# A change to a kernel

A Trainium2 kernel in raw Bass. Each change is traced through the code before it is run; then its result is given, and at the end why.

## The inputs

From the reference program:

~~~python
D_MODEL = 1024
BATCH = 1
SEQ = 1024
DEPTH = 1
DEC_BATCH = 1
DEC_SEQ = 32
PAST_LEN = 512
CHUNK = 64
NORM_EPS = 1e-6
ML_HEADS = 4
ML_HEAD_DIM = 128
ML_WIDTH = ML_HEADS * ML_HEAD_DIM
SWA_HEADS = 8
SWA_KV_HEADS = 2
SWA_GROUP = SWA_HEADS // SWA_KV_HEADS
SWA_HEAD_DIM = 64
SWA_WIDTH = SWA_HEADS * SWA_HEAD_DIM
SWA_KV_WIDTH = SWA_KV_HEADS * SWA_HEAD_DIM
WINDOW = 128
WINDOW_CHUNKS = WINDOW // CHUNK
ROPE_THETA = 500000.0
ROPE_DIM = SWA_HEAD_DIM // 4
MIX_WIDTH = ML_WIDTH + SWA_WIDTH
IN_SPLITS = (ML_WIDTH, 2 * ML_WIDTH, 3 * ML_WIDTH, 4 * ML_WIDTH, 4 * ML_WIDTH + ML_HEADS, 4 * ML_WIDTH + 2 * ML_HEADS, 4 * ML_WIDTH + 2 * ML_HEADS + SWA_WIDTH, 4 * ML_WIDTH + 2 * ML_HEADS + SWA_WIDTH + SWA_KV_WIDTH)
IN_COLS = 4 * ML_WIDTH + 2 * ML_HEADS + SWA_WIDTH + 2 * SWA_KV_WIDTH
PEER_HEADS = 8
N_KEYS = 128
N_EXPERTS = N_KEYS * N_KEYS
PEER_TOPK = 16
PEER_KEY_DIM = 256
PEER_HALF = PEER_KEY_DIM // 2
PEER_BLOCK = 128
~~~

The reference program's inputs, by name, type and shape:

~~~text
x_prompt: float32 [1, 1024, 1024]
x_sample: float32 [1, 32, 1024]
cache_swa_k: float32 [1, 1, 128, 2, 64]
cache_swa_v: float32 [1, 1, 128, 2, 64]
state_mlstm_c: float32 [1, 1, 4, 128, 128]
state_mlstm_n: float32 [1, 1, 4, 128]
state_mlstm_m: float32 [1, 1, 4]
norm_mix_w: float32 [1, 1024]
w_in: float32 [1, 1024, 2824]
mlstm_if_bias: float32 [1, 8]
mlstm_norm_w: float32 [1, 512]
swa_sinks: float32 [1, 8]
w_out: float32 [1, 1024, 1024]
norm_ffn_w: float32 [1, 1024]
peer_w_q: float32 [1, 1024, 2048]
peer_sub_keys_1: float32 [1, 128, 128]
peer_sub_keys_2: float32 [1, 128, 128]
peer_u: float32 [1, 16384, 1024]
peer_v: float32 [1, 16384, 1024]
norm_final_w: float32 [1024]
~~~

## The kernel

This version passes the check below. Parts that the changes do not touch are left out, as marked.

~~~python
from contextlib import ExitStack
import concourse.bass as bass
import numpy as np
from concourse import mybir
F32 = mybir.dt.float32
U32 = mybir.dt.uint32
I32 = mybir.dt.int32
ALU = mybir.AluOpType
ACT = mybir.ActivationFunctionType
AX = mybir.AxisListType
P = 128
D = 1024
DC = D // P
# ... lines 14 to 25 left out
PH, NK, TOPK = 8, 128, 16
QC = 2 * PH
EPS = 1e-6
BIG = 1e30
LOW = -3.0e38
TILES = 1 + SEQ // P
SAMPLE = TILES - 1
OFF_Q, OFF_K, OFF_O = 0, MW, 2 * MW
OFF_G = 3 * MW
OFF_SQ = OFF_G + 2 * MH
OFF_SK = OFF_SQ + QH * HD
OFF_SV = OFF_SK + KVH * HD
PJ = OFF_SV + KVH * HD
# ... lines 39 to 46 stand in the diff
ORDER = [0, 1, 2, 3, 5, 6, 7, SAMPLE, FIRST]
AT_S, AT_LAST = TILES - 2, TILES - 1
CHUNKS_AGAIN = [2, 5, 0, 1, 3, 4]
JOB_AT = [0, 4, 8, 12, 14]
PERIOD = 18
JOBS = len(JOB_AT)
TRANSPOSE_AT = {AGAIN - 1: FIRST, AGAIN + 2: FIRST + 1, AGAIN + 6: FIRST + 2, AGAIN + 10: FIRST + 3, AGAIN + 12: FIRST + 4}
RMS_AT = {AGAIN - 1: FIRST, AGAIN + 1: FIRST + 1, AGAIN + 5: FIRST + 2, AGAIN + 9: FIRST + 3, AGAIN + 11: FIRST + 4}
HT_AT = {AGAIN - 1: FIRST, AGAIN + 2: FIRST + 1, AGAIN + 6: FIRST + 2, AGAIN + 10: FIRST + 3, AGAIN + 12: FIRST + 4}
JOB_ACT = {0: 3, 1: 7, 2: 11, 3: 13, 4: 17}
SUM_PE, SUM_ACT = 14, 15
NORM_AT = {t + 2: m for t, m in RMS_AT.items()}
PE_AT = [("qk_transpose", 0, 5), ("gate_sums", 0, 11), ("spread_max", 0, 15), ("products", 0, 21), ("outer", 0, 25),
# ... lines 60 to 102 left out
def job_copied(q):
    p, i = divmod(q, JOBS)
# ... lines 105 to 123 left out
def program(nc, x_prompt, x_sample, cache_k, cache_v, st_c, st_n, st_m, norm_mix_w, w_in, if_bias, mnorm_w, sinks,
            w_out, norm_ffn_w, w_q, keys_1, keys_2, peer_u, peer_v, norm_final_w, rot_tab,
            y, kp, vp, cp, np_, mp, ks, vs, cs, ns, ms):
    xp_d = x_prompt.rearrange("a s d -> (a s) d")
    xs_d = x_sample.rearrange("a s d -> (a s) d")
    u_d = peer_u.rearrange("a e d -> (a e) d")
    v_d = peer_v.rearrange("a e d -> (a e) d")
    proj_d = nc.dram_tensor("proj_scratch", (TILES * P, COLS), F32, kind="Internal").ap()
    def x_rows(m):
        return xs_d if m == SAMPLE else xp_d[m * P:(m + 1) * P, :]
    def row0(m):
        return 0 if m == SAMPLE else (m + 1) * P
    with ExitStack() as ctx:
        def sb(name, shape, dt=F32):
            return ctx.enter_context(nc.sbuf_tensor(name, shape, dt))
        def sem(name):
# ... lines 140 to 148 stand in the diff
        reg = sb("reg", [P, 2052])
        qkT = reg[:, 0:1024].rearrange("p (h t) -> p h t", h=8)
        junk = reg[:, 512:1024].rearrange("p (h e) -> p h e", h=MH)
        dT = reg[:, 1024:1536].rearrange("p (h t) -> p h t", h=MH)
        num = reg[:, 1536:2052].rearrange("p (h e) -> p h e", h=MH)
        rows = reg[0:MH, 1536:1920].rearrange("p (a t) -> p a t", a=3)
        rt = reg[:, 1024:1024 + 4 * (QH + KVH) * ROT].rearrange("p (i h r) -> p i h r", i=4, r=ROT)
        qr = reg[:, 0:512].rearrange("p (j g d) -> p j g d", j=GRP, g=KVH)
        qTs = reg[:, 512:1024].rearrange("p (j t) -> p j t", j=GRP)
# ... lines 158 to 163 stand in the diff
        ct = sb("ct", [P, MH, 129])
        mb = sb("mb", [P, MH])
        mrow = sb("mrow", [MH, 1])
        ktw = sb("ktw", [P, 2 * P])
        vprev = sb("vprev", [P, P])
        sc = sb("sc", [P, QC, NK])
        rot = sb("rot", [P, 2 * ROT])
        g8 = sb("g8", [P, 8])
        gab = sb("gab", [P, 3, MH])
        lf = sb("lf", [P, 2, MH])
        acol = sb("acol", [P, MH])
        bsum = sb("bsum", [P, 8])
        ea = sb("ea", [P, 12])
# ... lines 177 to 181 left out
        nmw = sb("nmw", [P, DC])
# ... lines 183 to 197 left out
        wk = sb("wk", [P, 2, TOPK, SUB])
        part = sb("part", [P, 512])
# ... lines 200 to 202 left out
        rept = sb("rept", [P, SUB])
# ... lines 204 to 211 left out
        ffw = sb("ffw", [SUB + DC, P])
        kT = sb("kT", [P, 2, NK])
        epsc = sb("epsc", [P, 1])
        x1 = [ring[:, b, :] for b in range(2)]
        tail = DC * COLS
        hT1 = [a.rearrange("p (k t) -> p k t", k=DC) for a in (ring[:, 2, :], weights[:, tail:tail + D], ch[1][:, :], xt[1][:, :])]
        wout_first = [ring[:, 4 + 4 * b:8 + 4 * b, :].rearrange("p a d -> p (a d)").rearrange("p (k c) -> p k c", k=DC) for b in range(2)]
        wq_first = [ring[:, 4 + 2 * b:6 + 2 * b, :].rearrange("p a d -> p (a d)").rearrange("p (k c) -> p k c", k=DC) for b in range(4)]
        room = weights[:, DC * D + 2 * PH * 2 * NK:]
        wpiece = [room[:, 2048 * b:2048 * (b + 1)].rearrange("p (k c) -> p k c", k=4) for b in range(3)]
        hT1_again = [a.rearrange("p (k t) -> p k t", k=DC) for a in
                     (reg[:, 0:1024], room[:, 6144:7168], room[:, 7168:8192], room[:, 9216:9472], room[:, 8192:9216])]
        po_again = [room[:, 9472:9984], room[:, 9984:10496]]
        x1_again = [reg[:, 1024:2048], room[:, 10496:11520]]
# ... lines 226 to 232 stand in the diff
        nm8 = ch[1][0:DC, 3 * P:4 * P]
        mx = ctx.enter_context(nc.psum_tensor("mx", [P, 4, 512], F32))
        h2p = ctx.enter_context(nc.psum_tensor("h2p", [P, D], F32))
        acc = ctx.enter_context(nc.psum_tensor("acc", [P, D], F32))
        pbank = [acc[:, c % 2 * 512:c % 2 * 512 + PC[c][1]] for c in range(NC_)]
        unit_bank = [acc[:, 0:512], acc[:, 512:1024]]
        bcol, blast = mx[:, 0, 0:4], mx[:, 0, 4:8]
        gcol, glast = mx[:, 0, 8:12], mx[:, 0, 12:16]
        brow, arow = mx[0:MH, 0, 16:144], mx[0:MH, 0, 144:272]
        const_in, pool_const, const_ready = sem("const_in"), sem("pool_const"), sem("const_ready")
        nmw_in, keys_landed, nmw_transposed, nmw_ready = sem("nmw_in"), sem("keys_landed"), sem("nmw_transposed"), sem("nmw_ready")
        win_in, x1_in, x1_again_in = [sem(f"win_in{c}") for c in range(NC_)], [sem("x1_in0"), sem("x1_in1")], [sem("x1_again_in0"), sem("x1_again_in1")]
        rms1_ready, rinv1_ready, h1_transposed = sem("rms1_ready"), sem("rinv1_ready"), sem("h1_transposed")
        hT1_act, hT1_dve, chunk_ready = sem("hT1_act"), sem("hT1_dve"), sem("chunk_ready")
# ... lines 247 to 252 stand in the diff
        gates_ready, softplus_ready, lf_ready = sem("gates_ready"), sem("softplus_ready"), sem("lf_ready")
        qk_transposed, mqT_ready, mkT_ready = sem("qk_transposed"), sem("mqT_ready"), sem("mkT_ready")
        sums_ready, qk_ready, grow_ready = sem("sums_ready"), sem("qk_ready"), sem("grow_ready")
        gb_ready, dT_ready, exparg_ready, ex_ready = sem("gb_ready"), sem("dT_ready"), sem("exparg_ready"), sem("ex_ready")
        wT_ready, num_ready, inter_ready = sem("wT_ready"), sem("num_ready"), sem("inter_ready")
        den_ready, dc_ready, state_ready, mrms_ready = sem("den_ready"), sem("dc_ready"), sem("state_ready"), sem("mrms_ready")
        rope_ready, qr_ready, swa_transposed = sem("rope_ready"), sem("qr_ready"), sem("swa_transposed")
        sqT_ready, skT_ready, swa_scored = sem("sqT_ready"), sem("skT_ready"), sem("swa_scored")
        smarg_ready, probs_ready, probs_transposed = sem("smarg_ready"), sem("probs_ready"), sem("probs_transposed")
        pT_act, pT_dve, attn_ready, cat_ready = sem("pT_act"), sem("pT_dve"), sem("attn_ready"), sem("cat_ready")
        rows_transposed, t8_act, t8_dve = sem("rows_transposed"), sem("t8_act"), sem("t8_dve")
        mixed_ready, x2_ready, rms2_ready, h2_ready = sem("mixed_ready"), sem("x2_ready"), sem("rms2_ready"), sem("h2_ready")
        query_ready, qT_ready, keys_scored, sc_ready = sem("query_ready"), sem("qT_ready"), sem("keys_scored"), sem("sc_ready")
        stashed, summed, half_used = sem("stashed"), sem("summed"), sem("half_used")
        wpiece_in, po_again_out = [sem(f"wpiece_in{i}") for i in range(3)], [sem("po_again_out0"), sem("po_again_out1")]
        topk_done, h2p_set = sem("topk_done"), sem("h2p_set")
        u_in = [sem(f"u_in{i}") for i in range(NU)]
        v_in = [sem(f"v_in{i}") for i in range(NV)]
        u_free, v_free = sem("u_free"), sem("v_free")
        exp_ready, dots_done, gelu_ready, wk_ready = sem("exp_ready"), sem("dots_done"), sem("gelu_ready"), sem("wk_ready")
        part_ready, sub_ready, sub_out = sem("part_ready"), sem("sub_ready"), sem("sub_out")
        yrms_ready, y_ready, y_out = sem("yrms_ready"), sem("y_ready"), sem("y_out")
        fiw_set = sem("fiw_set")
        wout_first_in, wq_first_in = [sem(f"wout_first_in{i}") for i in range(2)], [sem(f"wq_first_in{i}") for i in range(4)]
        first_used, first_scored, first_kept = sem("first_used"), sem("first_scored"), sem("first_kept")
        outs_done, st_ready, st_copied, st_out = sem("outs_done"), sem("st_ready"), sem("st_copied"), sem("st_out")
        def copy_probs(eng, half, n):
            copy = eng.copy if half == 0 else eng.tensor_copy
            src = mx[:, 2 * half:2 * half + 2, :].rearrange("p b (h w t) -> p (b h) w t", h=2, w=2)
            dst = pT[:, 4 * half:4 * half + 4, :, :]
# ... lines 283 to 286 left out
        def _(sp):
# ... lines 288 to 299 left out
            def load_piece(i):
                c0, w = PC[CHUNKS_AGAIN[i // 2]]
                k0 = i % 2 * 4 * P
                sp.dma_start(wpiece[i % 3][:, :, 0:w], w_in[0, k0:k0 + 4 * P, c0:c0 + w].rearrange("(k p) c -> p k c", p=P)).then_inc(wpiece_in[i % 3], 16)
# ... lines 304 to 308 left out
            def load_p(m):
# ... lines 310 to 316 left out
                sp.dma_start(pj[0:n, 0:OFF_O], proj_d[r:r + n, 0:2 * MW]).then_inc(p_in, 16)
                sp.dma_start(vx[0:n, :, 0:MD], proj_d[r:r + n, 2 * MW:3 * MW].rearrange("t (h e) -> t h e", h=MH)).then_inc(p_in, 16)
                sp.dma_start(pj[0:n, OFF_O:PJ], proj_d[r:r + n, 3 * MW:COLS]).then_inc(p_in, 16)
# ... lines 320 to 328 left out
            def store_state(c, n_, m_, count):
                sp.wait_ge(st_copied, count)
                sp.dma_start(c[0, 0].rearrange("h e d -> e h d"), ch[count - 1][:, 0:MW].rearrange("e (h d) -> e h d", h=MH)).then_inc(st_out, 16)
                sp.dma_start(n_[0, 0], ch[count - 1][0:MH, 512:640]).then_inc(st_out, 16)
                sp.dma_start(m_[0, 0].rearrange("(h a) -> h a", a=1), mrow[:, :]).then_inc(st_out, 16)
            def store_unit(n):
                c, m = UNITS[n]
                sp.wait_ge(chunk_dve if n % 2 else chunk_act, 3 + n // 2 + 1)
                (c0, w), b = PC[c], UNIT_PO[n]
                sp.dma_start(proj_d[row0(m):row0(m) + P, c0:c0 + w], po[b][:, 0:w]).then_inc(proj_out[b], 16)
            def load_win(c):
                c0, w = PC[c]
                sp.dma_start(win_s[c], w_in[0, :, c0:c0 + w].rearrange("(k p) c -> p k c", p=P)).then_inc(win_in[c], 16)
            def load_wq(k):
                sp.dma_start(wq_s[:, k:k + 2, :], w_q[0, k * P:(k + 2) * P, :].rearrange("(k p) c -> p k c", p=P)).then_inc(wq_in, 16)
            def load_wout_first(b):
                sp.dma_start(wout_first[b], w_out[0, :, b * 512:b * 512 + 512].rearrange("(k p) c -> p k c", p=P)).then_inc(wout_first_in[b], 16)
# ... lines 346 to 353 stand in the diff
                    load_piece(i)
                load_x1_again(FIRST + 1)
                load_p(FIRST)
                load_piece(2)
                for p in range(NC_):
                    for i in range(JOBS - 1):
                        if p == 0 and i < 3:
                            load_x1_again(FIRST + 2 + i)
                        store_again(p, i)
                    if p + 1 < NC_:
                        sp.wait_ge(half_used, p + 1)
                        load_piece(2 * p + 3)
                    sp.wait_ge(chunk_ready, NC_ * FIRST + JOBS * (p + 1))
# ... lines 367 to 383 left out
            sp.dma_start(ffw[0:DC, :], norm_ffn_w[0].rearrange("(k c) -> k c", c=P)).then_inc(const_in, 16)
            sp.dma_start(ffw[SUB:SUB + DC, :], norm_final_w.rearrange("(k c) -> k c", c=P)).then_inc(const_in, 16)
# ... lines 386 to 404 left out
            sp.wait_ge(mixed_ready, 1)
# ... lines 406 to 414 left out
            sp.wait_ge(query_ready, 2)
            load_wq_first(7)
            for n in range(BEHIND + 1, BEHIND + 3):
                store_unit(n)
            for b in range(10):
                sp.wait_ge(proj_out[b], stored(b, BEHIND + 3))
            load_p(1)
            for n in range(BEHIND + 3, len(UNITS)):
                store_unit(n)
                if UNITS[n][1] == FIRST - 1:
                    sp.wait_ge(chunk_ready, NC_ + n + 1)
                    load_wq(2 * (UNITS[n][0] - 2))
# ... lines 427 to 432 stand in the diff
                if m == SAMPLE:
                    sp.wait_ge(rope_ready, SAMPLE)
                    sp.dma_start(kp[0, 0].rearrange("s g d -> s (g d)"), pj[:, OFF_SK:OFF_SV]).then_inc(outs_done, 16)
                    sp.dma_start(vp[0, 0].rearrange("s g d -> s (g d)"), pj[:, OFF_SV:PJ]).then_inc(outs_done, 16)
                    store_state(cp, np_, mp, 1)
                    sp.wait_ge(st_out, 16 * 3)
                    sp.dma_start(ch[0][:, 0:MW].rearrange("e (h d) -> e h d", h=MH), st_c[0, 0].rearrange("h e d -> e h d")).then_inc(state_in, 16)
                    sp.dma_start(ch[0][0:MH, 512:640], st_n[0, 0]).then_inc(state_in, 16)
                    sp.dma_start(ch[0][:, 640:768], cache_k[0, 0].rearrange("s g d -> s (g d)")).then_inc(state_in, 16)
                    sp.dma_start(vprev[:, :], cache_v[0, 0].rearrange("s g d -> s (g d)")).then_inc(state_in, 16)
                    sp.dma_start(mb[:, :], st_m[0, 0].partition_broadcast(P)).then_inc(state_in, 16)
# ... lines 444 to 449 stand in the diff
            sp.dma_start(ks[0, 0, WIN - DEC:WIN].rearrange("s g d -> s (g d)"), pj[0:DEC, OFF_SK:OFF_SV]).then_inc(outs_done, 16)
            sp.dma_start(vs[0, 0, WIN - DEC:WIN].rearrange("s g d -> s (g d)"), pj[0:DEC, OFF_SV:PJ]).then_inc(outs_done, 16)
            store_state(cs, ns, ms, 2)
            store_y(TILES - 2)
            store_y(TILES - 1)
            sp.wait_ge(st_out, 16 * 6)
            sp.wait_ge(outs_done, 16 * 6)
            sp.wait_ge(y_out, 16 * TILES)
        @block.gpsimd
        def _(pool):
            for t, v in ((ident, 0.0), (triu, 1.0), (dmask, 0.0), (ones, 1.0), (wmask, 0.0), (ea, 0.0)):
                pool.memset(t[:], v)
            pool.iota(iota_i[:, :], [[1, TOPK]], base=0, channel_multiplier=0)
            pool.drain()
            pool.affine_select(out=ident[:, :], in_=ident[:, :], compare_op=ALU.not_equal, fill=1.0, base=0,
                               pattern=[[-1, P]], channel_multiplier=1)
            for t, fill in ((triu, 0.0), (dmask, BIG)):
                pool.affine_select(out=t[:, :], in_=t[:, :], compare_op=ALU.is_ge, fill=fill, base=0,
                                   pattern=[[1, P]], channel_multiplier=-1)
            pool.memset(wmask[:, 0:2], -BIG)
            pool.memset(wmask[0:CHUNK, 3:4], -BIG)
            pool.drain().then_inc(pool_const, 1)
            def gather_u(g, k):
                n = TOPK * g + k
                if k == 0:
# ... lines 475 to 492 stand in the diff
            for g in range(GROUPS):
                for k in range(TOPK):
                    if g + 1 < GROUPS:
                        gather_u(g + 1, k)
                    gather_v(g, k)
        @block.scalar
        def _(act):
            S = nc.scalar
            def rms1(m):
                a, b = m if m < FIRST else m - FIRST, m % 2
                if m < FIRST:
                    act.wait_ge(x1_in[b], 16 * (m // 2 + 1))
# ... lines 505 to 514 left out
                S.activation(nr1[:, a, 1:2], nr1[:, a, 0:1], ACT.Sqrt, scale=1.0 / D, bias=epsc[:, 0:1])
                act.drain().then_inc(rms1_ready, 1)
            def hT1_copy(m):
# ... lines 518 to 520 left out
                to, src = (hT1[m], h2p[:, 0:512]) if m < FIRST else (hT1_again[m - FIRST], mx[:, 0, :])
# ... lines 522 to 547 left out
            def sum_copy(p):
# ... lines 549 to 551 left out
                S.copy(po_again[1][0:SUB, 0:w], mx[0:SUB, 1, 0:w])
                act.drain().then_inc(chunk_act, 1)
            def unit_copy(n):
# ... lines 555 to 559 left out
                S.activation(po[b][:, 0:PC[c][1]], unit_bank[n % 2][:, 0:PC[c][1]], ACT.Copy, scale=nr1[:, m, 2:3])
# ... lines 561 to 578 left out
            def copy_state_out(count):
                act.wait_ge(st_ready, count)
                S.copy(ch[count - 1][:, 0:MW], mx[:, 0, :])
                S.copy(ch[count - 1][0:MH, 512:640], mx[0:MH, 1, 0:P])
                act.drain().then_inc(st_copied, 1)
            def mix(s, i, m):
# ... lines 585 to 609 left out
                elif s == "squares":
# ... lines 611 to 615 left out
                    S.activation(pj[0:n, OFF_O:OFF_G], pj[0:n, OFF_O:OFF_G], ACT.Sigmoid)
                    act.drain().then_inc(mrms_ready, 1)
                elif s == "order_heads":
                    act.wait_ge(rope_ready, m + 1)
                    S.activation(qr[0:n], pj[0:n, OFF_SQ:OFF_SK].rearrange("p (g j d) -> p j g d", g=KVH, j=GRP), ACT.Copy, scale=HD ** -0.5)
# ... lines 621 to 637 left out
                elif s in ("cat_copy", "h2_copy"):
                    second = int(s == "h2_copy")
                    act.wait_ge(rows_transposed, 2 * m + 1 + second)
                    S.copy(t8[:, 4:8, 0:n], mx[:, 1, :].rearrange("p (k t) -> p k t", k=4)[:, :, 0:n])
                    act.drain().then_inc(t8_act, 1)
                elif s == "norm_root":
                    act.wait_ge(x2_ready, m + 1)
                    S.activation(ch[m % 2][0:n, :], xt[m % 2][0:n, :], ACT.Square, accum_out=nr[0:n, 0:1])
                    act.drain()
                    S.activation(nr[0:n, 1:2], nr[0:n, 0:1], ACT.Sqrt, scale=1.0 / D, bias=epsc[0:n, 0:1])
                    act.drain().then_inc(rms2_ready, 1)
                elif s == "query_copy" and m == SAMPLE:
# ... lines 650 to 653 left out
                    elif i == 2:
                        act.wait_ge(query_ready, 4 * m + 2)
                        S.copy(qT[:, :, 0:n].rearrange("p (b c) t -> p b c t", b=4), mx[:, :, 0:4 * SUB].rearrange("p b (c t) -> p b c t", c=4))
# ... lines 657 to 691 left out
            def gather_parts(q):
                s = q % 4
                other = slice((s + 2) % 4 * SUB, (s + 2) % 4 * SUB + SUB)
# ... lines 695 to 698 left out
                S.copy(part[other, :], acc[other, 512:])
                act.drain().then_inc(part_ready, 1)
            def square_rows(q):
                m, s = q // 4, q % 4
                act.wait_ge(sub_out, q + 1)
                if s == 3 or m == SAMPLE:
# ... lines 705 to 707 left out
                    S.activation(part[0:n, :], xt[m % 2][0:n, 0:512], ACT.Square, scale=D ** -0.5, accum_out=yr[0:n, 0:1])
                    act.drain()
                    S.activation(yr[0:n, 3:4], yr[0:n, 0:1], ACT.Identity, bias=epsc[0:n, 0:1])
                    S.activation(part[0:n, :], xt[m % 2][0:n, 512:], ACT.Square, scale=D ** -0.5, accum_out=yr[0:n, 4:5])
# ... lines 712 to 763 left out
        def _(dve):
# ... lines 765 to 770 left out
            for q in range(P // SUB):
                r = slice(q * SUB, (q + 1) * SUB)
# ... lines 773 to 781 left out
            def hT1_copy(m):
                n = rows_of(ORDER[m])
                dve.wait_ge(h1_transposed, m + 1)
                V.tensor_tensor(hT1[m][:, 4:8, 0:n], h2p[:, 512:].rearrange("p (k t) -> p k t", k=4)[:, :, 0:n], bc(nmw[:, 4:8].unsqueeze(2), P, 4, n), ALU.mult)
                dve.drain().then_inc(hT1_dve, 1)
            def chunk_copy(c):
                dve.wait_ge(chunk_ready, c + 1)
                V.tensor_scalar(first[c], pbank[c], nr1[:, 0, 2:3], None, ALU.mult)
                dve.drain().then_inc(chunk_dve, 1)
            def unit_copy(n):
# ... lines 792 to 795 left out
                V.tensor_scalar(po[b][:, 0:PC[c][1]], unit_bank[n % 2][:, 0:PC[c][1]], nr1[:, m, 2:3], None, ALU.mult)
                dve.drain().then_inc(chunk_dve, 1)
            def set_nmw():
                dve.wait_ge(nmw_transposed, 1)
                V.tensor_copy(nmw[:, :], mx[:, 2, 0:DC])
# ... lines 801 to 828 left out
            def mix(s, i, m):
                n = rows_of(m)
                if s == "gates":
# ... lines 832 to 838 left out
                    V.tensor_tensor(g8[0:n, :], pj[0:n, OFF_G:OFF_SQ], bias8[0:n, :], ALU.add)
                    dve.drain()
                    V.scalar_tensor_tensor(gab[0:n, 0, :], g8[0:n, 4:8], -1.0, g8[0:n, 4:8], ALU.mult, ALU.max)
                    dve.drain().then_inc(gates_ready, 1)
                elif s == "qk_copy":
# ... lines 844 to 846 left out
                    V.tensor_scalar(lf[0:n, 1, :], lf[0:n, 0, :], -1.0, None, ALU.mult)
                    dve.drain().then_inc(lf_ready, 1)
                    dve.wait_ge(qk_transposed, m + 1)
                    V.tensor_scalar(qkT[:, 4:8, 0:n], mx[:, 3, :].rearrange("p (h t) -> p h t", h=4)[:, :, 0:n], MD ** -0.5, None, ALU.mult)
# ... lines 851 to 863 left out
                elif s == "decay_args":
                    dve.wait_ge(gb_ready, m + 1)
                    V.tensor_tensor(ea[0:n, 0:4], mb[0:n, :], gcol[0:n, :], ALU.subtract)
                    V.scalar_tensor_tensor(ea[0:n, 4:8], gcol[0:n, :], -1.0, bsum[0:n, 0:4], ALU.mult, ALU.subtract)
# ... lines 868 to 871 left out
                elif s == "decay_weights":
                    dve.wait_ge(dT_ready, m + 1)
                    dve.wait_ge(qk_ready, m + 1)
                    pk = pj[0:n, OFF_K:OFF_O].rearrange("p (h d) -> p h d", h=MH)
                    V.scalar_tensor_tensor(pk, pk, MD ** -0.5, bc(dT[0:n, :, n - 1:n], n, MH, MD), ALU.mult, ALU.mult)
                    dve.drain()
                    V.tensor_tensor(dT[0:n, :, 0:n], mx[0:n, 2, :].rearrange("p (h t) -> p h t", h=MH)[:, :, 0:n], dT[0:n, :, 0:n], ALU.mult)
                    dve.drain().then_inc(wT_ready, 1)
                elif s == "mlstm_out":
# ... lines 881 to 886 left out
                    V.scalar_tensor_tensor(d4[0:n, 0, :], den, -1.0, den, ALU.mult, ALU.max)
# ... lines 888 to 892 left out
                elif s == "new_state":
                    dve.wait_ge(dc_ready, m + 1)
                    for h in range(MH):
                        V.scalar_tensor_tensor(ct[:, h, :], ct[:, h, :], ex[:, 8 + h:9 + h], mx[:, 2 + h // 2, h % 2 * 129:h % 2 * 129 + 129], ALU.mult, ALU.add)
                    dve.drain().then_inc(state_ready, 1)
                elif s == "rotate":
                    qk = pj[0:n, OFF_SQ:OFF_SV].rearrange("p (h d) -> p h d", d=HD)
# ... lines 900 to 902 left out
                    for j, (a, b) in enumerate(((xa, cos), (xb, sin), (xb, cos), (xa, sin))):
                        V.tensor_tensor(rt[0:n, j], a, b, ALU.mult)
# ... lines 905 to 908 left out
                elif s == "mlstm_cat":
# ... lines 910 to 912 left out
                    V.tensor_tensor(d4[0:n, 5, :], d4[0:n, 0, :], d4[0:n, 2, :], ALU.mult)
# ... lines 914 to 916 left out
                    for h in range(MH):
                        V.scalar_tensor_tensor(ch[m % 2][0:n, h * MD:(h + 1) * MD], num[0:n, h, 0:MD], d4[0:n, 5, h:h + 1],
                                               pj[0:n, OFF_O + h * MD:OFF_O + (h + 1) * MD], ALU.mult, ALU.mult)
# ... lines 920 to 927 left out
                elif s == "softmax_args":
# ... lines 929 to 931 left out
                    V.tensor_scalar(s8[0:n, 1, :], s8[0:n, 5, :], -1.0, None, ALU.mult)
# ... lines 933 to 943 left out
                elif s == "concat":
                    dve.wait_ge(attn_ready, m + 1)
                    V.tensor_tensor(ch[m % 2][0:n, MW:D].rearrange("p (h d) -> p h d", h=QH), mx[0:n, 0, :].rearrange("p (h d) -> p h d", h=QH),
                                    bc(s8[0:n, 5, :].unsqueeze(2), n, QH, HD), ALU.mult)
                    if m < SAMPLE - 1:
                        V.tensor_copy(ktw[:, 0:WIN], ktw[:, WIN:2 * WIN])
                        V.tensor_copy(vprev[:, :], pj[:, OFF_SV:PJ])
# ... lines 951 to 958 left out
                elif s == "cat_copy":
                    dve.wait_ge(rows_transposed, 2 * m + 1)
                    V.tensor_tensor(t8[:, 0:4, 0:n], mx[:, 0, :].rearrange("p (k t) -> p k t", k=4)[:, :, 0:n],
                                    bc(mnw[:, :].unsqueeze(2), P, MH, n), ALU.mult)
                    dve.drain().then_inc(t8_dve, 1)
                elif s == "h2_copy":
                    dve.wait_ge(rows_transposed, 2 * m + 2)
                    V.tensor_copy(t8[:, 0:4, 0:n], mx[:, 0, :].rearrange("p (k t) -> p k t", k=4)[:, :, 0:n])
                    dve.drain().then_inc(t8_dve, 1)
                elif s == "residual":
                    dve.wait_ge(mixed_ready, m + 1)
# ... lines 970 to 972 left out
                elif s == "normalise":
# ... lines 974 to 976 left out
                    V.scalar_tensor_tensor(ch[m % 2][0:n, :], xt[m % 2][0:n, :], nr[0:n, 2:3],
                                           mx[0:n, 0:2, :].rearrange("p b c -> p (b c)"), ALU.mult, ALU.mult)
                    dve.drain().then_inc(h2_ready, 1)
            def topk(g, stage):
# ... lines 981 to 1013 left out
                elif stage == 4:
                    V.max_index(sel[:, 0:8], tp[:, 0:8], cd)
                    V.tensor_scalar(ntop[:, g % 3:g % 3 + 1], tp[:, 0:1], -1.0, None, ALU.mult)
# ... lines 1017 to 1022 left out
                elif stage == 8:
# ... lines 1024 to 1028 left out
                    V.tensor_tensor(cand, cand, bc(i2f[:, 0, :].unsqueeze(1), P, TOPK, TOPK), ALU.mult)
                elif stage == 9:
# ... lines 1031 to 1034 left out
                    V.tensor_tensor(cand, cand, bc(i2f[:, 1, :].unsqueeze(1), P, TOPK, TOPK), ALU.mult)
                    dve.drain()
                    V.tensor_reduce(r2[:, 1, :], cand, AX.X, ALU.add)
                elif stage == 10:
                    V.scalar_tensor_tensor(idx[:, g % 4, :], r2[:, 0, :], float(NK), r2[:, 1, :], ALU.mult, ALU.add)
                    dve.drain().then_inc(topk_done, 1)
            def weigh(g):
# ... lines 1042 to 1045 left out
                V.scalar_tensor_tensor(coef[:, g % 2, :], gl[:, :], ez[:, 1:2], ew[:, :], ALU.mult, ALU.mult)
# ... lines 1047 to 1049 left out
                V.tensor_tensor(wk[:, g % 2, :, :], bc(rept[:, :].unsqueeze(1), P, TOPK, SUB), bc(coef[:, g % 2, :].unsqueeze(2), P, TOPK, SUB), ALU.mult)
                dve.drain().then_inc(wk_ready, 1)
            def add_rows(q):
                m, s = q // 4, q % 4
                r = slice(s * SUB, (s + 1) * SUB)
                dve.wait_ge(sub_ready, q + 1)
                V.tensor_tensor(xt[m % 2][r, :], xt[m % 2][r, :], acc[r, :], ALU.add)
                dve.drain().then_inc(sub_out, 1)
            def finish(m):
# ... lines 1059 to 1063 left out
                V.scalar_tensor_tensor(xt[m % 2][0:n, :], xt[m % 2][0:n, :], yr[0:n, 2:3], mx[0:n, 2:4, :].rearrange("p b c -> p (b c)"), ALU.mult, ALU.mult)
# ... lines 1065 to 1072 left out
                    mix(s, i, 0)
                    if s == "normalise":
                        unit_copy(BEHIND)
            for stage in range(11):
                topk(0, stage)
            steps = by_slot(DVE_AT)
            for g in range(-1, GROUPS - 1):
                for k in range(TOPK):
                    t, n = TOPK * g + k, TOPK * (g + 1) + k
                    ahead = k == 0 and g % 2 and 0 < g < GROUPS - 3 and g != 8 * FIRST - 3
                    if ahead:
                        weigh(g)
                        topk(g + 3, 0)
# ... lines 1086 to 1092 stand in the diff
                    if k == (1 if AGAIN <= t < slot_of(FIRST, 0) and g % 2 == 0 else 0) and g >= 0 and not ahead:
                        weigh(g)
                    if t in UNIT_DVE:
                        unit_copy(UNIT_DVE[t])
                    if k == 6 and g > 0 and g % 2 == 0:
                        add_rows(g // 2 - 1)
                    if k == 14 and g == 8 * SAMPLE:
                        finish(SAMPLE - 1)
                    if g < 0:
                        if k <= 10:
                            topk(1, k)
                    elif g == 0:
                        for stage in (2 * k, 2 * k + 1):
# ... lines 1106 to 1123 left out
        def _(pe):
            T = nc.tensor
            def transpose1(m):
                n, b = rows_of(ORDER[m]), m % 2
                if m < FIRST:
                    pe.wait_ge(x1_in[b], 16 * (m // 2 + 1))
                    x, to = x1[b], [h2p[:, 0:512], h2p[:, 512:]]
# ... lines 1131 to 1138 left out
                for k in range(DC):
                    last = T.transpose(to[k // 4][:, k % 4 * P:k % 4 * P + n], x[0:n, k * P:(k + 1) * P], ident[0:n, 0:n])
                last.then_inc(h1_transposed, 1)
            def project(c):
# ... lines 1143 to 1148 left out
                for k in range(DC):
                    last = T.matmul(pbank[c], hT1[0][:, k, :], win_s[c][:, k, :], start=k == 0, stop=k == DC - 1)
                last.then_inc(chunk_ready, 1)
            def project_unit(n, halves=(0, 1)):
                c, m = UNITS[n]
                for half in halves:
                    if half == 0:
# ... lines 1156 to 1159 left out
                    for k in range(4 * half, 4 * half + 4):
                        last = T.matmul(unit_bank[n % 2][:, 0:PC[c][1]], hT1[m][:, k, :], win_s[c][:, k, :], start=k == 0, stop=k == DC - 1)
                    if half == 1:
                        last.then_inc(chunk_ready, 1)
            def job(p, i, half):
                c, q = CHUNKS_AGAIN[p], JOBS * p + i
                w, bank = PC[c][1], mx[:, 2 + q % 2, 0:PC[c][1]]
                if half == 0:
# ... lines 1168 to 1171 left out
                if i == 0:
                    n = 2 * p + half
                    pe.wait_ge(wpiece_in[n % 3], 16 * (n // 3 + 1))
                if i == AT_S - FIRST:
                    for a in range(2):
                        for j in range(4):
                            k = 2 * j + a
                            last = T.matmul(mx[j * SUB:(j + 1) * SUB, 2 + q % 2, 0:w], hT1_again[i][:, k, 0:SUB], wpiece[(2 * p + k // 4) % 3][:, k % 4, 0:w],
                                            start=a == 0, stop=a == 1)
                else:
                    for k in range(4):
                        last = T.matmul(bank, hT1_again[i][:, 4 * half + k, :], wpiece[(2 * p + half) % 3][:, k, 0:w], start=half + k == 0, stop=half == 1 and k == 3)
                if half == 1 or i == AT_S - FIRST:
# ... lines 1185 to 1187 left out
            def sum_parts(p):
                w = PC[CHUNKS_AGAIN[p]][1]
                pe.wait_ge(chunk_act, 3 * FIRST + 6 * p + 4)
                T.matmul(mx[0:SUB, 1, 0:w], rept[:, :], parts_s[:, 0:w], start=True, stop=True).then_inc(summed, 1)
# ... lines 1192 to 1203 left out
            def transpose_nmw():
                pe.wait_ge(nmw_in, 16)
                T.transpose(mx[:, 2, 0:DC], nm8, ident[0:DC, 0:DC]).then_inc(nmw_transposed, 1)
# ... lines 1207 to 1212 left out
            def transpose_state():
                pe.wait_ge(state_in, 16 * 6)
                for h in range(MH):
                    T.transpose(mx[:, 0, h * P:(h + 1) * P], ch[0][:, h * P:(h + 1) * P], ident[:, :])
                T.transpose(mx[:, 1, 0:MH], ch[0][0:MH, 512:640], ident[0:MH, 0:MH])
                T.transpose(mx[:, 2, 0:P], ch[0][:, 640:768], ident[:, :]).then_inc(stateT_ready, 1)
# ... lines 1219 to 1224 left out
            def mix(s, i, m):
                n = rows_of(m)
                if s == "qk_transpose":
# ... lines 1228 to 1239 left out
                    for a, off in ((0, OFF_Q), (1, OFF_K)):
                        for h in range(MH):
                            last = T.transpose(mx[:, 2 + a, h * P:h * P + n], pj[0:n, off + h * MD:off + (h + 1) * MD], ident[0:n, 0:n])
# ... lines 1243 to 1273 left out
                elif s == "outer":
                    pe.wait_ge(inter_ready, m + 1)
                    for h in range(MH):
                        last = T.matmul(mx[:, 2 + h // 2, h % 2 * 129:h % 2 * 129 + 129], pj[0:n, OFF_K + h * MD:OFF_K + (h + 1) * MD], vx[0:n, h, :], start=True, stop=True)
                    last.then_inc(dc_ready, 1)
                elif s == "attn_transpose":
# ... lines 1280 to 1283 left out
                    T.transpose(mx[:, 1, 0:n], pj[0:n, OFF_SK:OFF_SV], ident[0:n, 0:n]).then_inc(swa_transposed, 1)
                elif s == "attn_scores":
# ... lines 1286 to 1291 left out
                    for h in range(QH):
                        r = slice(h // GRP * HD, h // GRP * HD + HD)
# ... lines 1294 to 1302 left out
                elif s == "attn_out":
                    pe.wait_ge(pT_act, m + 1)
                    pe.wait_ge(pT_dve, m + 1)
                    for h in range(QH):
                        g = h // GRP * HD
                        T.matmul(mx[0:n, 0, h * HD:(h + 1) * HD], pT[:, h, 0, 0:n], vprev[:, g:g + HD], start=True, stop=False)
                        last = T.matmul(mx[0:n, 0, h * HD:(h + 1) * HD], pT[0:n, h, 1, 0:n], pj[0:n, OFF_SV + g:OFF_SV + g + HD], start=False, stop=True)
                    last.then_inc(attn_ready, 1)
                elif s == "final_weights":
                    if m >= 2:
                        final_weights()
                elif s in ("cat_transpose", "h2_transpose"):
                    pe.wait_ge(cat_ready if s == "cat_transpose" else h2_ready, m + 1)
                    for k in range(DC):
                        last = T.transpose(mx[:, k // 4, k % 4 * P:k % 4 * P + n], ch[m % 2][0:n, k * P:(k + 1) * P], ident[0:n, 0:n])
                    last.then_inc(rows_transposed, 1)
                elif s == "ffn_weights":
                    pe.wait_ge(t8_act, 2 * m + 1)
                    pe.wait_ge(t8_dve, 2 * m + 1)
# ... lines 1322 to 1337 stand in the diff
                    elif m == 0 and i == 3:
                        last.then_inc(first_used, 1)
                elif s == "query":
                    if i == 0:
                        pe.wait_ge(t8_act, 2 * m + 2)
                        pe.wait_ge(t8_dve, 2 * m + 2)
                        if m in (1, FIRST):
                            pe.wait_ge(wq_in, 16 * (4 if m == 1 else 7))
                    if m == SAMPLE:
                        query_sample(i)
                        return
                    if m == 0 and i % 2 == 0:
                        pe.wait_ge(wq_first_in[i // 2 % 4], 16 * (i // 8 + 1))
                    for k in range(DC):
                        w = wq_first[i // 2 % 4][:, k, i % 2 * NK:(i % 2 + 1) * NK] if m == 0 else wq_s[:, k, i * NK:(i + 1) * NK]
                        last = T.matmul(mx[:, i // 4, i % 4 * P:i % 4 * P + n], w, t8[:, k, 0:n], start=k == 0, stop=k == DC - 1)
# ... lines 1354 to 1357 left out
                elif s == "score_keys":
                    if i == 0:
                        pe.wait_ge(qT_ready, 4 * (m + 1) if m < SAMPLE else 4 * SAMPLE + 2)
                    if i * SUB < n:
                        for c in range(8 if m == 0 and i == 0 else 0, QC):
                            q, col = c // 2 % 4 * SUB, (c // 8 * 2 + c % 2) * NK
                            last = T.matmul(mx[q:q + SUB, i, col:col + NK], qT[:, c, i * SUB:(i + 1) * SUB], kT[:, c % 2, :], start=True, stop=True)
                        if (i + 1) * SUB == n:
                            last.then_inc(keys_scored, 1)
            def query_sample(i):
                if i < DC:
                    for j in range(4):
                        last = T.matmul(mx[j * SUB:(j + 1) * SUB, 0, :], t8[:, i, 0:SUB], wq_s[:, i, j * 512:(j + 1) * 512], start=i == 0, stop=i == DC - 1)
                    if i == DC - 1:
                        last.then_inc(query_ready, 1)
                elif i == 10:
                    pe.wait_ge(qT_ready, 4 * SAMPLE + 1)
                    for c in range(QC):
                        j = slice(c // 4 * SUB, (c // 4 + 1) * SUB)
                        last = T.transpose(mx[:, c // 4, c % 4 * SUB:(c % 4 + 1) * SUB], qrow[j, c % 4 * NK:(c % 4 + 1) * NK], ident[j, j])
                    last.then_inc(query_ready, 1)
            def score_first():
                pe.wait_ge(qT_ready, 2)
                for c in range(8):
                    q = c // 2 * SUB
                    last = T.matmul(mx[q:q + SUB, 0, c % 2 * NK:(c % 2 + 1) * NK], qT[:, c, 0:SUB], kT[:, c % 2, :], start=True, stop=True)
                last.then_inc(first_scored, 1)
            def final_weights():
                for k in range(DC):
                    last = T.matmul(mx[:, 2 + k // 4, k % 4 * P:(k % 4 + 1) * P], ident[SUB:SUB + DC, SUB + k:SUB + k + 1].broadcast_to([DC, P]),
                                    ffw[SUB:SUB + DC, :], start=True, stop=True)
                last.then_inc(fiw_set, 1)
            def spread_rows(q):
                m, s = q // 4, q % 4
                r = slice(s * SUB, (s + 1) * SUB)
# ... lines 1393 to 1395 left out
                for half in range(2):
                    cols = slice(half * 512, half * 512 + 512)
                    for j in range(4):
                        last = T.matmul(h2p[j * SUB:(j + 1) * SUB, cols], ident[r, r], ch[m % 2][r, cols], start=True, stop=True)
                last.then_inc(h2p_set, 1)
            def gather_parts(q):
                m, s = q // 4, q % 4
                r = slice(s * SUB, (s + 1) * SUB)
                other = slice((s + 2) % 4 * SUB, (s + 2) % 4 * SUB + SUB)
                pe.wait_ge(part_ready, q + 1)
                T.matmul(acc[r, 512:], ident[other, other], part[other, :], start=True, stop=True).then_inc(sub_ready, 1)
# ... lines 1407 to 1427 left out
            for g in range(-1, GROUPS):
                for k in range(TOPK):
                    t = TOPK * g + k
                    if t in UNIT_PE:
                        project_unit(UNIT_PE[t])
                    if k == 2 and g > 0 and g % 2 == 0:
                        gather_parts(g // 2 - 1)
                    if k == TOPK - 1 and g % 2 == 0 and g + 2 < GROUPS:
                        spread_rows(g // 2 + 1)
                    if g >= 0 and t > 0:
                        if k == 0 or t == 1:
                            pe.wait_ge(wk_ready, g + 1)
                            if g % 2 == 0:
                                begin_parts(g // 2)
                        for n in (0, 1) if t == 1 else (t,):
# ... lines 1443 to 1449 stand in the diff
                        mix(s, i, m)
                    if t in TRANSPOSE_AT:
                        transpose1(TRANSPOSE_AT[t])
                    for p in range(NC_):
                        for i, at in enumerate(JOB_AT):
                            for half in range(2):
                                if t == AGAIN + PERIOD * p + at + 2 * half and (half == 0 or i != AT_S - FIRST):
                                    job(p, i, half)
                        if t == AGAIN + PERIOD * p + SUM_PE:
                            sum_parts(p)
                    if t == window(SAMPLE) + 1:
                        store_state(1)
                    if t == window(SAMPLE) + 13:
# ... lines 1463 to 1469 left out
_INS = ["x_prompt", "x_sample", "cache_swa_k", "cache_swa_v", "state_mlstm_c", "state_mlstm_n", "state_mlstm_m",
        "norm_mix_w", "w_in", "mlstm_if_bias", "mlstm_norm_w", "swa_sinks", "w_out", "norm_ffn_w", "peer_w_q",
        "peer_sub_keys_1", "peer_sub_keys_2", "peer_u", "peer_v", "norm_final_w"]
_OUTS = [(TILES * P, D), (1, 1, WIN, KVH, HD), (1, 1, WIN, KVH, HD), (1, 1, MH, MD, MD), (1, 1, MH, MD), (1, 1, MH),
# ... lines 1474 to 1481 left out
def kernel(**inputs):
# ... lines 1483 to 1496 left out
    return (y[P:].reshape(1, SEQ, D), y[:DEC].reshape(1, DEC, D), *got[1:])
~~~

## The check

Each version is built for the chip and then run in the instruction-level simulator with its race detector on. The run must end, and the outputs must be finite and agree with the reference within bounds. A version can fail by a data race, a semaphore race, a deadlock, NaN or inf, wrong values, a read of memory that it has not written, or a refusal by the build. The simulator fills memory that was never written with NaN and refuses most reads of bytes that still belong to an earlier tile.

## Change 1, to the kernel above

~~~diff
--- before.py
+++ after.py
@@ -39,8 +39,10 @@
 PC = [(c, min(512, COLS - c)) for c in range(0, COLS, 512)]
 NC_ = len(PC)
 SUB = 32
-NU = 6
-NV = 7
+RU, RV = 6, 7
+NU = 8
+NV = 9
+WK = 4
 GROUPS = 2 * (SEQ // SUB + 1)
 FIRST = 4
 AGAIN = 304
@@ -140,9 +142,12 @@
             return ctx.enter_context(nc.semaphore(name))
         weights = sb("weights", [P, DC * 2 * PH * NK + DC * D])
         win_s = [weights[:, DC * c0:DC * (c0 + w)].rearrange("p (k c) -> p k c", k=DC) for c0, w in PC]
-        wout_s = weights[:, 0:DC * D].rearrange("p (k c) -> p k c", k=DC)
+        wout_s = weights[:, 0:WK * D].rearrange("p (k c) -> p k c", k=WK)
         wq_s = weights[:, DC * D:].rearrange("p (k c) -> p k c", k=DC)
-        ring = sb("ring", [P, NU + NV, D])
+        ring = sb("ring", [P, RU + RV, D])
+        spare = [weights[:, (WK + i) * D:(WK + i + 1) * D] for i in range(NU - RU + NV - RV)]
+        u_slot = [ring[:, b, :] for b in range(RU)] + spare[:NU - RU]
+        v_slot = [ring[:, RU + b, :] for b in range(RV)] + spare[NU - RU:]
         pj = sb("pj", [P, PJ])
         xt = [sb(f"xt{i}", [P, D]) for i in range(2)]
         ch = [sb(f"ch{i}", [P, D]) for i in range(2)]
@@ -158,6 +163,7 @@
         sm = reg[:, 0:2048].rearrange("p (h s) -> p h s", h=QH)
         t8 = reg[:, 0:1024].rearrange("p (k t) -> p k t", k=DC)
         qrow = reg[:, 1024:1536]
+        wout_pass = [pj[:, 0:D], pj[:, D:2 * D], reg[:, D:2 * D]]
         pT = pj[:, 0:2048].rearrange("p (h b t) -> p h b t", h=QH, b=2)
         qT = pj[:, 0:2048].rearrange("p (c t) -> p c t", c=QC)
         vx = sb("vx", [P, MH, 129])
@@ -226,7 +232,7 @@
         parts_s = room[:, 11520:12032]
         stash = pj[:, 0:QC * NK]
         po = [sc[:, 4 * b:4 * b + 4, :].rearrange("p c k -> p (c k)") for b in range(4)]
-        po += [part[:, :]] + [ring[:, NU + 4, 0:512]] + [a[:, h * 512:h * 512 + 512] for a in (ring[:, NU + 5, :], ring[:, NU + 6, :]) for h in range(2)]
+        po += [part[:, :]] + [ring[:, RU + 4, 0:512]] + [a[:, h * 512:h * 512 + 512] for a in (ring[:, RU + 5, :], ring[:, RU + 6, :]) for h in range(2)]
         first = [pj[:, 0:512], pj[:, 512:1024], vx[:, :, 0:MD], pj[:, 1024:1536], pj[:, 1536:2048], pj[:, 2048:PJ]]
         keys_in = ch[1][:, 0:2 * P]
         mn4 = ch[1][0:MH, 2 * P:3 * P]
@@ -247,6 +253,7 @@
         chunk_act, chunk_dve = sem("chunk_act"), sem("chunk_dve")
         proj_out = [sem(f"proj_out{b}") for b in range(10)]
         wout_in, wq_in = sem("wout_in"), sem("wq_in")
+        wout_pass_in, wout_last_in = sem("wout_pass_in"), sem("wout_last_in")
         keysT_ready, keysT_copied = sem("keysT_ready"), sem("keysT_copied")
         state_in, stateT_ready, state_set = sem("state_in"), sem("stateT_ready"), sem("state_set")
         p_in, x_in = sem("p_in"), sem("x_in")
@@ -346,8 +353,16 @@
             def load_wq_first(j):
                 sp.dma_start(wq_first[j % 4], w_q[0, :, j * 256:j * 256 + 256].rearrange("(k p) c -> p k c", p=P)).then_inc(wq_first_in[j % 4], 16)
             def load_wout():
-                sp.dma_start(wout_s, w_out[0].rearrange("(k p) c -> p k c", p=P)).then_inc(wout_in, 16)
+                sp.dma_start(wout_s, w_out[0, 0:WK * P].rearrange("(k p) c -> p k c", p=P)).then_inc(wout_in, 16)
+            def pass_wout(m):
+                sp.wait_ge(attn_ready, m + 1)
+                for j in range(3):
+                    k = WK + j
+                    sp.dma_start(wout_pass[j], w_out[0, k * P:(k + 1) * P, :]).then_inc(wout_pass_in, 16)
+                sp.wait_ge(rows_transposed, 2 * m + 1)
+                sp.dma_start(ch[m % 2][:, :], w_out[0, (DC - 1) * P:DC * P, :]).then_inc(wout_last_in, 16)
             def project_again():
+                sp.wait_ge(mixed_ready, FIRST)
                 load_x1_again(FIRST)
                 sp.wait_ge(query_ready, 4 * FIRST)
                 for i in range(2):
@@ -427,6 +442,7 @@
             load_x(1)
             for b in range(10):
                 sp.wait_ge(proj_out[b], stored(b, len(UNITS)))
+            pass_wout(1)
             for m in range(2, TILES):
                 if m == FIRST:
                     project_again()
@@ -444,6 +460,7 @@
                     sp.dma_start(mrow[:, :], st_m[0, 0].rearrange("(h a) -> h a", a=1)).then_inc(state_in, 16)
                 if m != FIRST:
                     load_p(m)
+                pass_wout(m)
                 store_y(m - 2)
                 load_x(m)
             sp.wait_ge(rope_ready, TILES)
@@ -475,18 +492,18 @@
                     pool.wait_ge(topk_done, g + 1)
                 if n >= NU:
                     pool.wait_ge(u_free, n - NU + 1)
-                elif n >= NU - 2:
+                elif RU - 2 <= n < RU:
                     pool.wait_ge(query_ready, 3)
-                pool.indirect_dma_start(ring[:, n % NU, :], None, u_d,
+                pool.indirect_dma_start(u_slot[n % NU], None, u_d,
                                         bass.IndirectOffsetOnAxis(ap=idx[:, g % 4, k:k + 1], axis=0)).then_inc(u_in[n % NU], 16)
             def gather_v(g, k):
                 n = TOPK * g + k
                 if n >= NV:
                     pool.wait_ge(v_free, n - NV + 1)
-                elif n >= NV - 3:
-                    for b in {NV - 3: (5,), NV - 2: (6, 7), NV - 1: (8, 9)}[n]:
+                elif RV - 3 <= n < RV:
+                    for b in {RV - 3: (5,), RV - 2: (6, 7), RV - 1: (8, 9)}[n]:
                         pool.wait_ge(proj_out[b], stored(b, len(UNITS)))
-                pool.indirect_dma_start(ring[:, NU + n % NV, :], None, v_d,
+                pool.indirect_dma_start(v_slot[n % NV], None, v_d,
                                         bass.IndirectOffsetOnAxis(ap=idx[:, g % 4, k:k + 1], axis=0)).then_inc(v_in[n % NV], 16)
             for k in range(TOPK):
                 gather_u(0, k)
@@ -1086,7 +1103,7 @@
                     if k == 0 and g % 2:
                         dve.wait_ge(h2p_set, (g + 1) // 2 + 1)
                     dve.wait_ge(u_in[n % NU], 16 * (n // NU + 1))
-                    V.scalar_tensor_tensor(ring[:, n % NU, :], ring[:, n % NU, :], 1.0, h2p[:, :], ALU.mult, ALU.mult,
+                    V.scalar_tensor_tensor(u_slot[n % NU], u_slot[n % NU], 1.0, h2p[:, :], ALU.mult, ALU.mult,
                                            accum_out=dots[:, (g + 1) % 2, k:k + 1]).then_inc(u_free, 1)
                     if k == TOPK - 1:
                         dve.drain().then_inc(dots_done, 1)
@@ -1322,16 +1339,28 @@
                     for k in range(DC):
                         T.matmul(mx[0:n, k // 4, k % 4 * P:(k % 4 + 1) * P], ident[0:DC, k:k + 1].broadcast_to([DC, n]), ffw[0:DC, :], start=True, stop=True)
                 elif s == "out_proj":
-                    half, k0 = i // 4, i % 4 * 2
+                    pairs = [(i // 4, i % 4 * 2 + a) for a in range(2)]
+                    if m > 0:
+                        pairs = [divmod(2 * i + a, DC - 1) for a in range(2)] if i < DC - 1 else [(0, DC - 1), (1, DC - 1)]
                     if i == 0:
                         if m >= 2:
                             pe.wait_ge(y_ready, m - 1)
                         if m == 1:
                             pe.wait_ge(wout_in, 16)
                     if m == 0 and i % 4 == 0:
-                        pe.wait_ge(wout_first_in[half], 16)
-                    for k in (k0, k0 + 1):
-                        w = wout_first[half][:, k, :] if m == 0 else wout_s[:, k, half * 512:half * 512 + 512]
+                        pe.wait_ge(wout_first_in[i // 4], 16)
+                    if m > 0 and i == WK // 2:
+                        pe.wait_ge(wout_pass_in, 16 * 3 * m)
+                    if m > 0 and i == DC - 1:
+                        pe.wait_ge(wout_last_in, 16 * m)
+                    for half, k in pairs:
+                        cols = slice(half * 512, half * 512 + 512)
+                        if m == 0:
+                            w = wout_first[half][:, k, :]
+                        elif k < WK:
+                            w = wout_s[:, k, cols]
+                        else:
+                            w = (wout_pass + [ch[m % 2][:, :]])[k - WK][:, cols]
                         last = T.matmul(mx[0:n, 2 + half, :], t8[:, k, 0:n], w, start=k == 0, stop=k == DC - 1)
                     if i == 7:
                         last.then_inc(mixed_ready, 1)
@@ -1443,7 +1472,7 @@
                             pe.wait_ge(v_in[n % NV], 16 * (n // NV + 1))
                             for half in range(2):
                                 cols, j = slice(half * 512, half * 512 + 512), (g // 2 + 2 * half) % 4 * SUB
-                                last = T.matmul(acc[j:j + SUB, cols], wk[:, g % 2, n % TOPK, :], ring[:, NU + n % NV, cols],
+                                last = T.matmul(acc[j:j + SUB, cols], wk[:, g % 2, n % TOPK, :], v_slot[n % NV][:, cols],
                                                 start=g % 2 == 0 and n % TOPK == 0, stop=g % 2 == 1 and k == TOPK - 1)
                             last.then_inc(v_free, 1)
                     for s, i, m in steps.get(t, ()):
~~~

### Trace

1. The hunks in order.
   - Constants: `RU, RV = 6, 7` keep the old ring split; `NU = 8`, `NV = 9`, `WK = 4`.
   - Buffers: `wout_s` shrinks to `weights[:, 0:4096]`. `spare` is four 1024-column pieces of `weights[:, 4096:8192]`. `ring` stays at 13 pieces. `u_slot` and `v_slot` take two spares each.
   - `wout_pass` aliases `pj[:, 0:1024]`, `pj[:, 1024:2048]`, `reg[:, 1024:2048]`.
   - `po` takes `RU` in place of `NU`: pieces 10, 11, 12, as before.
   - New semaphores `wout_pass_in`, `wout_last_in`.
   - SP: `load_wout` loads 4 row blocks; `pass_wout(m)` loads blocks 4 to 6 and block 7 into `ch[m % 2]`; `project_again` gains `sp.wait_ge(mixed_ready, FIRST)`.
   - Pool: gathers go to the slots, with the first-use waits rewritten in `RU`, `RV`.
   - DVE and PE: slot reads; `out_proj` gets a new order and two waits.

2. Sizes. No allocation grows: `weights` is 16384 + 8192 = 24576 columns, and `ring` is 13 pieces as before. `spare[3]` ends at (4+4)·1024 = 8192, exactly where `wq_s` begins. `wout_pass[2]` ends at column 2048 of 2052. Six semaphores are added (two u, two v, two pass).

3. Ring counts. u gather n goes to slot n % 8 and increments `u_in[n % 8]`; DVE waits 16·(n // 8 + 1). n=0 waits 16 on slot 0; n=8 waits `u_free` ≥ 1, then slot 0 reaches 32. For v, n=9 waits `v_free` ≥ 1 and PE waits `v_in[0]` ≥ 32. Each slot has its own semaphore and one transfer in flight, as the Trainium skill's DMA page asks. DVE and PE use the same modulus. These agree.

4. First use of the old ring pieces. u n=4,5 still wait `query_ready` 3, which guards `wq_first[0]` on pieces 4 and 5. v n=4 waits `proj_out[5]` (piece 10), n=5 waits 6 and 7 (piece 11), n=6 waits 8 and 9 (piece 12). The `po` list matches.

5. First use of the spares: u n=6,7 and v n=7,8 now have no wait of their own. Columns 4096 to 8192 are `win_s[1]` (c0 = 512, 8·512 = 4096). Could PE still be reading that chunk? The pool first waits `topk_done` ≥ 1 in `gather_u(0, 0)`, so tile 0's query and key scoring are over.
   The old `wout_s` also covered this chunk, and the call of `load_wout` lies in unprinted SP lines. The printed SP tail after `load_wq_first(7)` has no such call, so it comes earlier. PE's tile 0 query at i=14 waits `wq_first_in[3]` ≥ 32, which needs `load_wq_first(7)`. Hence whatever `load_wout` had to wait for, the last unit of chunk 1, was issued on PE before tile 0's query ended. Matmuls complete in order, so `query_ready`, then `topk_done`, covers those reads. No overlap follows.

6. `out_proj` order for m > 0. i=0: (0,0),(0,1). i=1: (0,2),(0,3). i=2: (0,4),(0,5). i=3: (0,6),(1,0). i=6: (1,5),(1,6). i=7: (0,7),(1,7). Each half starts at k=0 and stops at k=7, all 16 pairs occur once, and the halves lie in different banks, mx 2 and 3, so the skill's one-open-group-per-bank warning is respected. The first k ≥ 4 is at i=2, where `wout_pass_in` ≥ 48m is waited. k=7 is read only at i=7, after `wout_last_in` ≥ 16m. For m=0 the pairs reduce to the old ones.

7. Semaphore totals. Passes run for m = 1 to 8: `pass_wout(1)`, then the loop to 8. After pass m the totals are 48m and 16m, and pass m+1 waits `attn_ready` m+2, which PE reaches only past tile m. No later transfer can fill an earlier wait: m=1 gives 48, m=4 gives 192, m=8 gives 384.

8. What `pass_wout` overwrites. `pT` in pj 0:2048 is last read by `attn_out`, whose last matmul increments `attn_ready`. The o-gate at 1024:1536 was consumed before `pT` replaced it. Keys and values at 2056 onward are untouched, so `concat`'s copy to `vprev` and the `ks` store stay whole. In reg 1024:2048, `num` and `dT` are dead once `sm` covers them, and `t8` occupies 0:1024. Does DVE read `sm` after its `pT_dve` increment, for row sums? The lines between `softmax_args` and `concat` are left out; nothing printed shows such a read.

9. Block 7 into `ch[m % 2]`. It waits `rows_transposed` 2m+1, the increment of the cat transpose that reads `ch`. The next writer is `norm_root`, behind `x2_ready`, itself behind `mixed_ready`, after PE has read the block. For m=8 all 128 rows of `ch[0]` are written; the state loaded there was read by PE in `transpose_state`, earlier in PE's stream. That holds.

10. Later writers of the pass buffers. `qT` and `qrow` are written after `query_ready`, behind `out_proj` on PE. `load_p(m+1)` has its waits in left-out lines, but it already had to follow the reads of `qT`. `load_x1_again(FIRST)` writes `reg[:, 1024:2048]` as `x1_again[0]`; the new `mixed_ready` ≥ 4 means tile 3's `out_proj` is finished. The added wait closes that place.

11. Can SP be blocked before a needed pass? For m=1, all units must be stored first. v n=4 to 6 already wait on `proj_out` 5 to 9 at the full count, and PE consumes them at t = 4 to 6; query of tile 1 also needs four `load_wq`. The unit slots themselves are in left-out lines, but this places them early, ahead of the later `out_proj`. For m=4, `project_again` follows jobs whose last half is at 304 + 90 + 14 + 2 = 410. Job 0 reads `reg[:, 0:1024]` as late as 396, so mix 4 starts later.

12. Does the delay of `store_y(m-2)` and `load_x(m)` close a cycle? They now follow the cat transpose of m. `out_proj` waits `y_ready` m−1, produced by DVE without `load_x(m)`; x is first needed by `residual`, after `mixed_ready`. Up to `load_x(m)`, SP then only waits on things reached without it. No cycle appears.

13. Operands. The matmul weights are fp32 SBUF slices 512 wide starting at partition 0, and the output is one bank. Gather destinations and DVE's `u_slot` operands are [128, 1024] SBUF views. Nothing is out of bounds.

14. Weighing: no fault follows from the printed lines. The riskiest new access is the spare gathers over `win_s[1]`, closed by `pool.wait_ge(topk_done, g + 1)`; next is the write to `reg[:, 1024:2048]` after `attn_ready`, where an unseen late DVE read of `sm` would be a data race. The forecast is a pass.

Verdict before the run: it passes the check (chance of passing: 80 in 100).

### Result

The version passed the check. It also gave the right result on a Trainium2 chip.

## Why change 1 passed

A near version failed with a data race:

~~~text
RaceCondition: Single-core race (core 0)
WRITE(reg) without proper synchronization with prior op READ(reg) which is PE instruction #1949, but this WRITE is only synchronized with PE instructions through #1914. The current op is SDMA packets on HWDGE queue of SP (qSPDynamicHW) engines 0,1,2,3,4,5,6,7,8,9,10,11,12,13,14,15 (#84 on engine 0).
Prior Instruction I-20320 :  PE Matmult out=[dt.float32@mx_set+1024:[[2048, 128], [1, 512]]] in=[dt.float32@reg_set+1024:[[2052, 128], [1, 512]], dt.float32@reg_set+768:[[2052, 128], [1, 128]]] start_tensor_calc=False stop_tensor_calc=False tile_size=(128, 128) tile_position=(0, 0) 
[cut]
~~~

From that version to this one:

~~~diff
--- before.py
+++ after.py
@@ -363,4 +363,5 @@
                 sp.dma_start(ch[m % 2][:, :], w_out[0, (DC - 1) * P:DC * P, :]).then_inc(wout_last_in, 16)
             def project_again():
+                sp.wait_ge(mixed_ready, FIRST)
                 load_x1_again(FIRST)
                 sp.wait_ge(query_ready, 4 * FIRST)
~~~

The easiest place to break is `reg[:, 1024:2048]`, which this change gives a new reader, `out_proj` on PE. `wout_pass` has `reg[:, D:2 * D]` as its third piece, and `x1_again[0]` is the same columns.

In the near version SP's last printed PE waits before `load_x1_again(FIRST)` sit in `pass_wout(3)`, the later being `sp.wait_ge(rows_transposed, 2 * m + 1)`, that is 7. That proves only tile 3's cat transposes. The message's earlier op reads `reg_set+1024`, 512 wide, with stationary `reg_set+768`, into `mx_set+1024`: `wout_pass[2]`, `t8[:, 6, :]`, bank 2, so `out_proj` at half 0, k = 6. The writer is `load_x1_again(FIRST)`: the only differing line stands directly before it, and the next line, `sp.wait_ge(query_ready, 4 * FIRST)`, already covers tile 3's `out_proj` for every later DMA of SP.

The added `sp.wait_ge(mixed_ready, FIRST)` waits for 4. `mixed_ready` rises once per tile on the last `out_proj` matmul (i = 7), so 4 means tile 3 is finished; the skill says matmuls complete in program order. Before the change `out_proj` took its weights from `wout_s` in `weights` (for tile 0 from `wout_first` in `ring`), so it did not read these columns.

The deciding rule, from code and message: a DMA overwriting an operand that an engine other than its issuer reads needs a wait that covers that engine's last read. The version also ran correctly on the chip.

The trace in hindsight. Step 10 decided it: it pairs `load_x1_again(FIRST)` with `x1_again[0]` and reads `mixed_ready` ≥ 4 as the end of tile 3's `out_proj`, which is the pair that the near version's message and the differing line point to. Step 14 ranked other places as riskier, but step 10 had closed this one. Step 5 claims too much: `topk_done` ≥ 1 does not show that tile 0's query and key scoring are over, because `score_first` scores c = 0 to 7 of the first 32 rows after `qT_ready` 2, and `score_keys` then starts at c = 8. The u gathers 6 and 7 follow only the `query_ready` 3 wait of n = 4, which is not the end of that query, so the argument from i = 14 does not cover them. The v gathers 7 and 8 also follow the `topk_done` 2 wait of `gather_u(1, 0)`. 

Steps resting on left-out lines: 5 (where `load_wout` is called, what it waited for, and what `topk(0, …)` waits for), 8 (a late DVE read of `sm`), 9 (where `x2_ready` is raised and `transpose_state` is called), 10 (the body of `load_x1_again` and `load_p`'s waits), 11 (the slots of units and mixes) and 12 (`residual`). The passing run, with its race detector, settles the doubts of steps 5 and 8 and the deadlock questions of steps 11 and 12 for the simulator.

To carry over. When weights are streamed into a reused buffer, list every later DMA into those columns and check that each waits, directly or through another engine, on a semaphore raised by the last matmul reading them or by a later one, not only by an earlier stage of the same tile.
